# A change to a kernel

A Trainium2 kernel in raw Bass. Each change is traced through the code before it is run; then its result is given, and at the end why.

## The inputs

From the reference program:

~~~python
D_MODEL = 1024
BATCH = 1
SEQ = 256
DEPTH = 2
N_MEM = 256
D_MIX = D_MODEL
HGRN_DK = 128
HGRN_DV = 128
HGRN_WIDTH = D_MIX // 2
HGRN_HEADS = HGRN_WIDTH // HGRN_DV
HGRN_KW = HGRN_HEADS * HGRN_DK
FOX_DH = 64
FOX_WIDTH = D_MIX - HGRN_WIDTH
FOX_HEADS = FOX_WIDTH // FOX_DH
CHUNK = 64
Q_BLOCK = 128
D_FF = 2816
CROSS_HEADS = 4
CROSS_DH = D_MODEL // CROSS_HEADS
EPS = 1e-6
N_IN = 2 * HGRN_KW + 2 * HGRN_WIDTH + 3 * FOX_WIDTH + FOX_HEADS
SB_HEADS = 4
SB_HEAD_DIM = 64
RET_HEADS = 4
RET_QK_DIM = 64
RET_V_DIM = 128
RET_CHUNK = 128
ROPE_BASE = 10000.0
POOL_GROUPS = 4
POOL_GROUP_DIM = 64
POOL_WINDOWS = (2, 4, 8, 16)
N_BRANCHES = 3
SB_W = SB_HEADS * SB_HEAD_DIM
RET_QK_W = RET_HEADS * RET_QK_DIM
RET_V_W = RET_HEADS * RET_V_DIM
POOL_W = POOL_GROUPS * POOL_GROUP_DIM
SPLITS = (SB_W, SB_W, SB_W, RET_QK_W, RET_QK_W, RET_V_W, RET_V_W, POOL_W, N_BRANCHES * D_MODEL)
D_IN = SB_W * 3 + RET_QK_W * 2 + RET_V_W * 2 + POOL_W + N_BRANCHES * D_MODEL
def setup_inputs(seed=0):
    out = dict(first_inputs(seed))
    for name, value in second_inputs(seed + 1).items():
        if name != "x":
            out[name + "_2"] = value
    return out
def setup_inputs(seed=0):
    import zlib
    import numpy as np
    out = dict(_drawn_inputs(seed))
    spreads = {}
    factors = {'cross_norm': 6.251,
     'mem_norm': 3.914,
     'g_ffn1_2': 4.267,
     'pool_scale_2': 21.243,
     'g_ffn2_2': 35.432,
     'g_final_2': 23.091,
     'g_mix_2': 4.209}
    for name, (base, spread) in spreads.items():
        noise = np.random.default_rng([zlib.crc32(name.encode()), seed]).standard_normal(out[name].shape)
        drawn = base * np.exp(spread * noise) if base else spread * noise
        out[name] = __import__('jax').numpy.asarray(drawn.astype(out[name].dtype))
    for name, factor in factors.items():
        out[name] = (out[name] * factor).astype(out[name].dtype)
    return out
~~~

## The kernel

This version passes the check below. Parts that the changes do not touch are left out, as marked.

~~~python
from contextlib import ExitStack
import numpy as np
import concourse.bass as bass
from concourse import mybir
F32 = mybir.dt.float32
F32R = mybir.dt.float32r
I32 = mybir.dt.int32
ALU = mybir.AluOpType
ACT = mybir.ActivationFunctionType
AX = mybir.AxisListType.X
P = 128
SEQ, DM, DFF, DEPTH = 256, 1024, 2816, 2
TB = SEQ // P
# ... lines 14 to 29 left out
A_K = A_IN + 15
A_V = A_K + 4
A_OUT = A_V + 4
# ... lines 33 to 52 left out
X_HEADS, X_D = 8, 64
C_HEADS, C_D = 4, 256
PIECES = 2 * TB
# ... lines 56 to 59 left out
TABLES = (dict(level=128 * len(LEVELS), reset=256, fox_mask=384, ones=256),
          dict(neg_later=128, neg_ones=128, strict=128, cos=64, sin=64, decay=1024, pool=1536))
CONST_AT = {name: (sum(list(t.values())[:n]), cols) for t in TABLES for n, (name, cols) in enumerate(t.items())}
N_CONST = max(sum(t.values()) for t in TABLES)
def constants():
    c = np.zeros((2, P, N_CONST), np.float32)
    def part(name):
        at, cols = CONST_AT[name]
        return c[0 if name in TABLES[0] else 1][:, at:at + cols]
    i = np.arange(P)
    s, t = i[:, None], i[None, :]
    for n, m in enumerate(LEVELS):
# ... lines 72 to 78 stand in the diff
    part("strict")[:] = s < t
    half = 32
    freq = np.float32(10000.0) ** (-np.arange(half, dtype=np.float32) / half)
    ang = np.arange(SEQ, dtype=np.float32)[:, None] * freq[None, :]
    for name, f in (("cos", np.cos), ("sin", np.sin)):
        part(name)[:] = f(ang).reshape(TB, P, half).transpose(1, 0, 2).reshape(P, TB * half)
    for h, head in enumerate(HEAD_ORDER):
        g = np.log(1.0 - 2.0 ** (-5.0 - head))
        for o in range(2):
            d = t + o * P - s
            w = np.where(d >= 0, np.exp(np.maximum(d, 0) * g), 0.0) * 64 ** -0.5
            part("decay")[:, (h * 2 + o) * P:(h * 2 + o + 1) * P] = w
    for n, win in enumerate(POOL_WINDOWS):
        for m, (sb, tb) in enumerate(((0, 0), (0, 1), (1, 1))):
            S, T = s + sb * P, t + tb * P
            count = np.minimum(T + 1, win)
            w = ((S <= T) & (S > T - win)) / count - (S == T)
            part("pool")[:, (n * 3 + m) * P:(n * 3 + m + 1) * P] = w
    return c[0], c[1], np.eye(P, dtype=np.float32)
def build(nc, x, mem, gains, table_a, table_b, eye, lb, out_norm, f_bias, w_pool, pool_scale, W, out):
    with ExitStack() as ctx:
        def sb(name, shape, dt=F32):
            return ctx.enter_context(nc.sbuf_tensor(name, shape, dt))
        def sem(name):
            return ctx.enter_context(nc.semaphore(name))
        raw = sb("raw", [P, RING, 4, 512])
        whi = sb("whi", [P, RING, 4, 512], F32R)
        wlo = sb("wlo", [P, RING, 4, 512], F32R)
        xres = sb("xres", [P, TB, DM])
        xn = sb("xn", [P, TB, DM])
        hT = sb("hT", [P, KT, 2, TB, P], F32R)
        hT_hi, hT_lo = (hT[:, :, v].rearrange("p k t c -> p t k c") for v in range(2))
        gain = sb("gain", [P, DM])
        silu_g = sb("silu_g", [P, TB, 256])
        prod = sb("prod", [P, TB, 256])
        aT_hi = sb("aT_hi", [P, 2, TB, P], F32R)
        aT_lo = sb("aT_lo", [P, 2, TB, P], F32R)
        ident = sb("ident", [P, P])
        cst = sb("cst", [P, N_CONST])
        stat = sb("stat", [P, 2, 3, TB])
        lbt = sb("lbt", [P, DEPTH, H_HEADS])
        lbw = sb("lbw", [P, 3, H_HEADS])
# ... lines 121 to 127 stand in the diff
        fbias = sb("fbias", [8, DEPTH])
        wpool = sb("wpool", [64, DEPTH, 4, 64])
        wpool_l = sb("wpool_l", [64, 4, 64])
        pscale = sb("pscale", [P, DEPTH, 2])
        sst = sb("sst", [P, 5, 16])
        hst = sb("hst", [P, 3, 8])
        arena = sb("arena", [P, 18432])
# ... lines 135 to 141 left out
        (memx_, zf, hq, hk, hv, hg, fq, fk, fv, cum, tmp1, tmp2, lev2, att, attx, fpT, fcs) = take(
            2048, *[1024] * 11, 2048, 1024, 512, 512, 1024)
        memx = memx_.rearrange("p (t d) -> p t d", t=TB)
        fsc, fp = lev2[:, 0:1024], lev2[:, 1024:2048]
# ... lines 146 to 149 left out
        fin = sst[:, 0, :]
        ones_row, busy = prod[0:1, 0, 0:P], lev2[:, 0:P]
        GAIN_BANKS = (1, 3)
        LAST_ORDER = (0, 2, 1, 3)
# ... lines 154 to 160 stand in the diff
        HEAD_BANKS = ((0, 2), (5, 6))
        Q_BANKS = ((4, 5), (1, 3))
        CROSS_TURN = ((1, 3), (4, 7))
        KV_BANKS = ((4, 1), (0, 4), (1, 0), (4, 1))
# ... lines 165 to 168 left out
        ps = ctx.enter_context(nc.psum_tensor("ps", [P, 8, 512], F32))
        ACC, G, TR = 0, 4, 6
# ... lines 171 to 209 left out
        turn_lo = sem("turn_lo")
# ... lines 211 to 220 left out
        sstep = sem("sstep")
        lb_abs, lb_sp = sem("lb_abs"), sem("lb_sp")
        att_zero, h_sp, h_gate, h_sp2 = sem("att_zero"), sem("h_sp"), sem("h_gate"), sem("h_sp2")
        h_key, h_query, h_inv = sem("h_key"), sem("h_query"), sem("h_inv")
# ... lines 225 to 231 stand in the diff
        r_rot, r_turn, r_kT, r_score, r_dec, r_out, r_sq, r_sum, r_rms, r_y, r_yT, r_hi, r_lo = (
            sem(f"r_{n}") for n in ("rot", "turn", "kT", "score", "dec", "out", "sq", "sum", "rms", "y", "yT", "hi", "lo"))
        s_score, s_sp, s_fail, s_after, s_sum, s_exp, s_w, s_out, s_hi, s_lo = (
            sem(f"s_{n}") for n in ("score", "sp", "fail", "after", "sum", "exp", "w", "out", "hi", "lo"))
# ... lines 236 to 272 left out
            def step(ins):
                count[0] += 1
                ins.then_inc(done, 1)
                eng.wait_ge(done, base + count[0])
# ... lines 277 to 279 left out
        def _(sp):
# ... lines 281 to 285 left out
            def cols(a, b_):
                def parts(slot):
                    v = slot.rearrange("p k (t n) -> p k t n", t=2)
                    return [(v[:, :, t, :], src.rearrange("(k p) n -> p k n", p=P)) for t, src in enumerate((a, b_))]
# ... lines 290 to 295 left out
            def ffn(b, l, off, e):
                wg, wu, wd = W[b, e, "gate"], W[b, e, "up"], W[b, e, "down"]
                def gate_up(off, c, step):
                    for k in range(2):
                        if b == l == off == 0:
# ... lines 301 to 304 left out
                            for half in range(2):
                                at = k * 512 + half * 256
                                for t, w in enumerate((wg, wu)):
# ... lines 308 to 324 left out
            for l in range(DEPTH):
                ffn(0, l, A_FFN1, 0)
                w = W["w_in"]
                for n, c0 in enumerate((1536, 512, 0, None, 2048, 2560, 3072, 1024)):
# ... lines 329 to 359 left out
        def _(pool):
            pool.dma_start(ident[:, :], eye).then_inc(ident_loaded, 16)
            for l in range(DEPTH):
# ... lines 363 to 366 left out
                pool.wait_ge(h_cum, l + 1)
# ... lines 368 to 380 left out
                pool.tensor_tensor(o3, o3, hst[:, 2, :].unsqueeze(2).broadcast_to([P, 8, P]), ALU.mult).then_inc(pstep, 1)
                pool.wait_ge(pstep, 2 * l + 1)
                pool.tensor_tensor(o3, o3, onorm_l[:, :].unsqueeze(1).broadcast_to([P, 8, P]), ALU.mult).then_inc(pstep, 1)
# ... lines 384 to 392 left out
        def _(act):
# ... lines 394 to 406 left out
            def squares(src, n, add=None, junk=(sq_junk[:, 0:DM], sq_junk[:, DM:2 * DM])):
                st = stat[:, 1 if add is None else 0]
                for t in range(TB):
                    if add is not None:
                        act.wait_ge(x_ready, PIECES * add + 2 + t + 1)
# ... lines 412 to 414 left out
            def block_squares(n, add, t):
                act.wait_ge(x_ready, PIECES * add + 2 + t + 1)
# ... lines 417 to 449 left out
            def next_gain(b, n, T):
                act.wait_ge(xn_ready, PIECES * (xn_no(b, T) + 1))
                act.dma_start(gain[:, :], gains[n + 1:n + 2, :].broadcast_to([P, DM])).then_inc(gain_loaded, 16)
# ... lines 453 to 458 left out
            def row_out(r, bank=TR):
                act.wait_ge(row_made, r + 1)
                act.activation(rms_row, ps[:, bank, 0:SEQ], ACT.Copy).then_inc(row_ready, 1)
            def ffn(b, l, off, e, T, n, add):
# ... lines 463 to 473 left out
                def up_low(step, u, c=0):
                    wait_unit(act, b, l, u, c)
                    act.wait_ge(act_lo, FF_STEPS * f + step)
                    act.activation(prod[:, :, :], ps[:, G + 2:G + 4, SEQ:2 * SEQ], ACT.Copy).then_inc(up_rest, 1)
# ... lines 478 to 504 left out
                if (b, l, e) == (0, DEPTH - 1, 1):
                    act.wait_ge(xn_ready, PIECES * (T + 1))
                    act.dma_start(final_gain, gains[n + 1:n + 2, :].broadcast_to([P, DM])).then_inc(final_gain_loaded, 16)
                    act.dma_start(gain[:, :], gains[n + 2:n + 3, :].broadcast_to([P, DM])).then_inc(gain_loaded, 16)
# ... lines 509 to 546 left out
            def banks_out(b, l, u, banks, dst):
                wait_unit(act, b, l, u + 1)
                for n, bank in enumerate(banks):
# ... lines 550 to 556 left out
            for l in range(DEPTH):
# ... lines 558 to 591 left out
                for h in range(H_HEADS):
                    apart = act.activation(lev2[:, h * SEQ:(h + 1) * SEQ], tmp2[:, h * SEQ:(h + 1) * SEQ], ACT.Abs, bias=lb_l[:, 2, h:h + 1])
# ... lines 594 to 597 left out
                for h in range(H_HEADS):
                    act.activation(hk[:, h * SEQ:(h + 1) * SEQ], hk[:, h * SEQ:(h + 1) * SEQ], ACT.Exp, scale=-1.0,
# ... lines 600 to 632 left out
                split_hi(0, l, A_K + 3)
                act.wait_ge(h_sum, l + 1)
                act.activation(hst[:, 1, :], hst[:, 0, :], ACT.Sqrt, scale=1.0 / H_D, bias=EPS).then_inc(h_rms, 1)
                def fox_exp(h):
# ... lines 637 to 643 stand in the diff
                    last.then_inc(a_prob, 1)
                def fox_pT(h):
                    act.wait_ge(a_turn, l * X_HEADS + h + 1)
                    if h >= 2:
                        act.wait_ge(a_out, l * X_HEADS + h - 1)
                    act.activation(fp_t[h % 2], ps[:, G + 1, 0:384], ACT.Copy).then_inc(a_pT, 1)
                fox_exp(0)
                fox_exp(1)
# ... lines 652 to 674 stand in the diff
                split_hi(0, l, A_OUT + 1)
                banks_out(0, l, A_V + 2, KV_BANKS[3], hv)
                turn_out(T3, (2, 3))
                split_hi(0, l, A_OUT + 2)
# ... lines 679 to 690 left out
                def cross_exp(h):
# ... lines 692 to 694 left out
                    for t in range(TB):
                        i, at = 2 * h + t, h % 2 * 512 + t * SEQ
                        last = act.activation(fp[:, at:at + SEQ], ps[:, TR + h % 2, t * SEQ:(t + 1) * SEQ], ACT.Exp,
                                              bias=sst[:, 1, i:i + 1], accum_out=sst[:, 2, i:i + 1])
# ... lines 699 to 721 left out
            for l in range(DEPTH):
# ... lines 723 to 749 left out
                for i, what in enumerate(plan):
# ... lines 751 to 761 left out
                    if i == 3:
                        for t in range(TB):
                            act.wait_ge(r_turn, l * TB + t + 1)
                            act.activation(qk_rT.rearrange("p (k t c) -> p k t c", k=4, t=TB)[:, :, t, :],
                                           ps[:, TR + t, :].rearrange("p (k c) -> p k c", k=4), ACT.Copy).then_inc(r_kT, 1)
# ... lines 767 to 774 left out
                    if i == 9:
# ... lines 776 to 779 left out
                        act.activation(hst[:, 1, :], hst[:, 0, :], ACT.Sqrt, scale=1.0 / P, bias=EPS).then_inc(r_rms, 1)
# ... lines 781 to 795 left out
        def _(pe):
# ... lines 797 to 814 left out
            def turn_piece(b, T, i, banks=(TR, TR + 1)):
                h, t = divmod(i, 2)
                pe.wait_ge(xn_ready, PIECES * xn_no(b, T) + i + 1)
                if h:
                    pe.wait_ge(turn_lo, PIECES * T + i - 1)
# ... lines 820 to 822 left out
            def wait_piece(T, k0, t):
                pe.wait_ge(turn_lo, PIECES * T + k0 // 2 + t + 1)
# ... lines 825 to 863 left out
            def wide_unit(b, l, off, c, k0, first, last, gate_first=False):
# ... lines 865 to 867 left out
                for n0, n1 in ((0, 2), (2, 4)) if gate_first else ((0, 4),):
# ... lines 869 to 873 left out
                    for n, k in tiles:
                        mm = pe.matmul(ps[:, G + n, 0:SEQ], wlo[:, s, k, n * P:(n + 1) * P], both[k][:, 0:SEQ], start=False, stop=last and k == 3,
                                       skip_group_check=True)
# ... lines 877 to 941 left out
            def row(r, n, bank=TR):
                pe.wait_ge(inv_ready, n + 1)
                for t in range(TB):
                    mm = pe.transpose(ps[:, bank, t * P:(t + 1) * P], stat[:, 0, 2, t:t + 1].broadcast_to([P, P]), ident[:, :])
                mm.then_inc(row_made, 1)
            def ffn(b, l, off, e, T, n, T_next=None):
                f = ffn_no(b, l, e)
                r = row_no(b, l, (0, ROWS[b] - 1)[e])
                def turn_act():
                    pe.wait_ge(prod_ready, PRODS * f + TB)
                    for k in range(2):
                        for t in range(TB):
                            mm = pe.transpose(ps[:, ACC + 1, (2 * k + t) * P:(2 * k + t + 1) * P], prod[:, t, k * P:(k + 1) * P], ident[:, :])
                    mm.then_inc(act_turned, 1)
                def down(off, c, step, first, last):
                    lhs = from_hT(4) if last else lambda k: (aT_hi[:, k], aT_lo[:, k])
# ... lines 958 to 989 left out
            for l in range(DEPTH):
                T0, T1, T2, T3, T4, T5, T6 = (turn_no(0, l, j) for j in range(7))
# ... lines 992 to 1020 left out
                def turn_memory():
                    wait_taken(pe, 0, l, 5)
                    for i in (0, 1):
                        turn_piece(0, T2, i, MEM_BANKS[0])
# ... lines 1025 to 1028 left out
                for i, features in enumerate((False, True, True, None, True, True, False, False)):
                    if features is not None:
                        if i == 1:
                            pe.wait_ge(tables_loaded, 32)
                        if i == 5:
                            pe.wait_ge(f_logit, l + 1)
# ... lines 1035 to 1039 left out
                    s = slot_of(0, l, A_GATES)
                    wait_weights(0, l, A_GATES)
                    for k in range(KT):
                        cols = slice(k // 4 * 8, k // 4 * 8 + 8)
# ... lines 1044 to 1064 stand in the diff
                        pe.wait_ge(a_pT, l * X_HEADS + h)
                    for k in range(3):
                        mm = pe.transpose(ps[:, G + 1, k * P:(k + 1) * P], fp[:, h % 2 * 384 + k * P:h % 2 * 384 + (k + 1) * P], ident[:, :])
                    mm.then_inc(a_turn, 1)
                def fox_out(h):
                    pe.wait_ge(a_pT, l * X_HEADS + h + 1)
# ... lines 1071 to 1082 stand in the diff
                        fox_turn(j - 2)
                def hgrn_out():
                    for i in (2, 3):
                        if i == 2:
                            wait_taken(pe, 0, l, 6)
                        turn_piece(0, T2, i, MEM_BANKS[1])
# ... lines 1089 to 1103 left out
                features_unit(0, l, A_K, 0, KV_BANKS[0], True, False, T2, {1: hgrn_out, 3: slot(0)})
                features_unit(0, l, A_K + 1, 4, KV_BANKS[0], False, True, T2, {1: slot(1), 3: slot(2)})
                features_unit(0, l, A_K + 2, 0, KV_BANKS[1], True, False, None, {1: slot(3), 3: slot(4)}, free(7))
                features_unit(0, l, A_K + 3, 4, KV_BANKS[1], False, True, None, {1: slot(5), 3: slot(6)})
                tokens_unit(0, l, A_V, 0, 0, KV_BANKS[2], True, False, then=(slot(7), slot(8)), before_second=free(8))
                tokens_unit(0, l, A_V + 1, 0, 4, KV_BANKS[2], False, True, then=(slot(9), slot(10)))
                tokens_unit(0, l, A_V + 2, 0, 0, KV_BANKS[3], True, False, then=(None, turn_mixed), before_second=free(9))
                tokens_unit(0, l, A_V + 3, 0, 4, KV_BANKS[3], False, True)
                pe.wait_ge(xn_ready, PIECES * (T3 + 1))
                output(0, l, A_OUT, T3, T_next=T4, taken=10)
                def cross_score(h):
# ... lines 1115 to 1119 left out
                    q, k_ = (hg, fq)[h // 2], (zf, hq)[h // 2]
                    for t in range(TB):
                        for k in range(2):
                            at = (2 * (h % 2) + k) * SEQ
                            mm = pe.matmul(ps[:, TR + h % 2, t * SEQ:(t + 1) * SEQ], q[:, at + t * P:at + (t + 1) * P], k_[:, at:at + SEQ],
                                           start=(k == 0), stop=(k == 1))
                    mm.then_inc(c_score, 1)
                def cross_turn(h):
# ... lines 1128 to 1130 left out
                    for n in range(4):
                        mm = pe.transpose(ps[:, G, n * P:(n + 1) * P], fp[:, h % 2 * 512 + n * P:h % 2 * 512 + (n + 1) * P], ident[:, :])
# ... lines 1133 to 1170 left out
            for l in range(DEPTH):
                T0, T1, T2, T3 = (turn_no(1, l, j) for j in range(4))
                ffn(1, l, B_FFN1, 0, T0, norm_no(1, l, 0), T1)
                def rotated_turn():
                    for t in range(TB):
                        pe.wait_ge(r_rot, l * TB + t + 1)
                        for k in range(4):
                            mm = pe.transpose(ps[:, TR + t, k * P:(k + 1) * P], qk_rot[:, t * 512 + k * P:t * 512 + (k + 1) * P], ident[:, :])
# ... lines 1179 to 1274 left out
        def _(dve):
            dve.sem_inc(lo_ready, CREDIT)
            def split_lo(b, l, off, c=0, cols=512):
                s = slot_of(b, l, off)
                dve.wait_ge(hi_ready, unit(b, l, off, c) + 1)
                dve.tensor_tensor(wlo[:, s, :, 0:cols], raw[:, s, :, 0:cols], whi[:, s, :, 0:cols].bitcast(F32),
                                  ALU.subtract).then_inc(lo_ready, 1)
            def first_split_lo(u, half):
                for at in FIRST_PARTS[u, half]:
                    dve.wait_ge(*((hi_ready, u + 1) if at.stop == 4 else (first_hi, FIRST_COUNT[u, at.start])))
                    dve.tensor_tensor(wlo[:, u, at, :], raw[:, u, at, :], whi[:, u, at, :].bitcast(F32),
                                      ALU.subtract).then_inc(lo_ready if at.stop == 4 else first_lo, 1)
# ... lines 1287 to 1303 left out
            def joint_inverse(n):
                dve.wait_ge(sq_sum, 2 * n + 2)
                step(dve.tensor_scalar(stat[:, 0, 0, :], stat[:, 0, 0, :], EPS * DM, None, ALU.add))
                dve.scalar_tensor_tensor(out=stat[:, 1, 0, :], in0=stat[:, 0, 0, :], scalar=EPS, in1=stat[:, 1, 0, :],
                                         op0=ALU.mult, op1=ALU.add).then_inc(both_sums, 1)
# ... lines 1309 to 1317 left out
            def turn_out(T, pieces, banks=(TR, TR + 1)):
                for i in pieces:
# ... lines 1320 to 1322 left out
                    dve.tensor_tensor(at(hT_lo), ps[:, banks[t], :].rearrange("p (k c) -> p k c", k=4), at(hT_hi).bitcast(F32), ALU.subtract).then_inc(turn_lo, 1)
            def add(b, l, j, i, off, factor):
# ... lines 1325 to 1329 left out
                dve.scalar_tensor_tensor(out=piece(xres, i), in0=ps[:, ACC + 2 * t + h, :],
                                         scalar=stat[:, 0, 2, t:t + 1] if factor is None else factor, in1=piece(xres, i),
                                         op0=ALU.mult, op1=ALU.add).then_inc(x_ready, 1)
# ... lines 1333 to 1352 left out
            def ffn(b, l, off, e, T, n):
# ... lines 1354 to 1359 left out
                def first_rest():
                    dve.wait_ge(act_hi, FF_STEPS * f + 1)
                    dve.tensor_tensor(aT_lo[:, :, :, :], ps[:, ACC + 1, :].rearrange("p (k t c) -> p k t c", k=2, t=TB),
                                      aT_hi[:, :, :, :].bitcast(F32), ALU.subtract).then_inc(act_lo, 1)
                def sums(stp, u, c=0, gate_first=False):
# ... lines 1365 to 1368 left out
                    dve.tensor_reduce(silu_g[:, :, :], ps[:, G:G + 2, :].rearrange("p n (v c) -> p n c v", v=2), AX, ALU.add).then_inc(gate_sum, 1)
                    dve.wait_ge(row_ready, row_no(b, l, (0, ROWS[b] - 1)[e]) + 1)
                    dve.wait_ge(gate_sum, WIDE * f + stp)
                    dve.tensor_tensor(silu_g[:, :, :], silu_g[:, :, :], rms_row.unsqueeze(1).broadcast_to([P, 2, SEQ]), ALU.mult).then_inc(gate_scaled, 1)
                    dve.wait_ge(up_rest, WIDE * f + stp)
                    dve.tensor_tensor(prod[:, :, :], ps[:, G + 2:G + 4, 0:SEQ], prod[:, :, :], ALU.add).then_inc(up_sum, 1)
# ... lines 1375 to 1379 left out
                def rest(stp, hi=aT_hi, lo=aT_lo):
                    dve.wait_ge(act_hi, FF_STEPS * f + stp + 1)
                    dve.tensor_tensor(lo[:, :, :, :], prod[:, :, :].rearrange("p k (t c) -> p k t c", t=TB),
                                      hi[:, :, :, :].bitcast(F32), ALU.subtract).then_inc(act_lo, 1)
# ... lines 1384 to 1433 left out
            def last_output(off):
                seen, acc = PIECES * add_no(1, DEPTH, -1), (PIECES - 1) * acc_no(1, DEPTH - 1, ADDS[1] - 1)
                dve.wait_ge(gain_loaded, 16 * norm_no(1, DEPTH, 0))
                for n, i in enumerate(LAST_ORDER):
# ... lines 1438 to 1442 left out
                    dve.scalar_tensor_tensor(out=piece(xres, i), in0=ps[:, ACC + 2 * t + h, :], scalar=stat[:, 0, 2, t:t + 1], in1=piece(xres, i),
                                             op0=ALU.mult, op1=ALU.add).then_inc(x_ready, 1)
                    if n == PIECES - 1:
                        dve.wait_ge(last_sum, 2)
                        dve.tensor_scalar(fin[:, 4:5], fin[:, 2:3], 1.0 / DM, EPS, ALU.mult, ALU.add).then_inc(last_bias, 1)
# ... lines 1448 to 1463 left out
            def head_norm(squares, o, summed, rooted):
                dve.tensor_reduce(hst[:, 0, :], squares.rearrange("p (g c) -> p g c", g=8), AX, ALU.add).then_inc(summed, 1)
                dve.wait_ge(*rooted)
                step(dve.reciprocal(hst[:, 2, :], hst[:, 1, :]))
                o3 = o.rearrange("p (g c) -> p g c", g=8)
                step(dve.tensor_tensor(o3, o3, hst[:, 2, :].unsqueeze(2).broadcast_to([P, 8, P]), ALU.mult))
# ... lines 1470 to 1477 left out
            for l in range(DEPTH):
# ... lines 1479 to 1488 left out
                    scaled_out(0, l, hybrid(i), HYBRID_PAIRS[i], row_no(0, l, 1), [(dst, scale)])
                dve.wait_ge(loaded, N_LOADS * 16)
                dve.wait_ge(tables_loaded, 32)
                dve.memset(ln_lb[:, 0, :], MASKED)
# ... lines 1493 to 1499 stand in the diff
                inverse(norm_no(0, l, 2), 1)
                dve.wait_ge(gain_loaded, 16 * norm_no(0, l, 2) + 16)
                for i in range(PIECES):
                    dve.scalar_tensor_tensor(out=piece(xn, i), in0=piece(memx, i), scalar=stat[:, 1, 2, i % 2:i % 2 + 1],
# ... lines 1504 to 1508 left out
                dve.scalar_tensor_tensor(out=ln_lb[:, 1, :], in0=lbw[:, 0, :], scalar=0.0, in1=lbw[:, 1, :], op0=ALU.min, op1=ALU.subtract)
                step(dve.scalar_tensor_tensor(out=lbw[:, 2, :], in0=lbw[:, 0, :], scalar=0.0, in1=lbw[:, 1, :], op0=ALU.max, op1=ALU.add))
# ... lines 1511 to 1514 left out
                dve.tensor_tensor(lb_l[:, 2, :], lb_l[:, 1, :], lb_l[:, 0, :], ALU.subtract)
                dve.wait_ge(h_sp, l + 1)
                dve.scalar_tensor_tensor(out=hk, in0=zf, scalar=0.0, in1=tmp1, op0=ALU.max, op1=ALU.add)
                dve.scalar_tensor_tensor(out=tmp2, in0=zf, scalar=0.0, in1=tmp1, op0=ALU.min, op1=ALU.subtract).then_inc(h_gate, 1)
                dve.wait_ge(h_gate, l + 1)
                def head(m, h):
                    return m[:, h * SEQ:(h + 1) * SEQ]
                for h in range(H_HEADS):
                    last = dve.tensor_scalar(head(zf, h), head(tmp2, h), lb_l[:, 1, h:h + 1], lb_l[:, 0, h:h + 1], ALU.add, ALU.max)
# ... lines 1524 to 1529 left out
                dve.tensor_tensor(fcs_f, ps[0:8, TR, 0:SEQ], rms_row[0:8, :], ALU.mult).then_inc(f_logit, 1)
                dve.wait_ge(f_logit, l + 1)
                step(dve.tensor_scalar(fcs_f, fcs_f, fbias[:, l:l + 1], None, ALU.add))
# ... lines 1533 to 1535 left out
                step(dve.tensor_tensor(zf, zf, lev2[:, 0:1024], ALU.add))
                for h in range(H_HEADS):
                    last = dve.tensor_tensor_scan(head(cum, h), con("reset"), head(zf, h), 0.0, ALU.mult, ALU.add)
                last.then_inc(h_cum, 1)
# ... lines 1540 to 1546 left out
                def keep(n):
                    bank = ACC + 2 * (n % 2)
                    if n == 0:
                        dve.wait_ge(att_zero, l + 1)
                        dve.copy_predicated(att.rearrange("p (g c) -> p g c", c=P),
                                            ident[:, :].bitcast(I32).unsqueeze(1).broadcast_to([P, 8, P]),
# ... lines 1553 to 1556 left out
                    dve.copy_predicated(att.rearrange("p (g b c) -> p g b c", g=8, c=2 * m)[:, :, :, m:2 * m],
                                        con("level", (n - 1) * P, P).bitcast(I32).rearrange("p (b c) -> p b c", c=2 * m)[:, :, m:2 * m].unsqueeze(1).broadcast_to([P, 8, B, m]),
                                        ps[:, bank:bank + 2, :].rearrange("p a (g b c) -> p (a g) b c", g=4, c=2 * m)[:, :, :, m:2 * m]).then_inc(lev_kept, 1)
                split_lo(0, l, U + 10)
                projected(4, fq, X_D ** -0.5)
# ... lines 1562 to 1573 stand in the diff
                held = {0: U + 12, 1: U + 13, 3: U + 14, 5: A_K}
                for n in range(NL):
                    decayed(n)
                    if n + 1 < NL:
# ... lines 1578 to 1581 left out
                    if n == 1:
                        projected(5, fk)
# ... lines 1584 to 1595 left out
                dve.tensor_reduce(hst[:, 0, :], tmp1.rearrange("p (g c) -> p g c", g=8), AX, ALU.add).then_inc(h_sum, 1)
                split_lo(0, l, A_K + 3)
                def fox_max(h):
                    at = h % 2 * 384
                    dve.wait_ge(a_score, l * X_HEADS + h + 1)
                    if h >= 2:
# ... lines 1602 to 1623 stand in the diff
                dve.wait_ge(xn_ready, PIECES * T3 + 2)
                for t in range(TB):
                    dve.tensor_tensor(xn[:, t, 512:1024].rearrange("p (h d) -> p h d", h=X_HEADS),
                                      ps[:, ACC + 2 + t, :].rearrange("p (h d) -> p h d", h=X_HEADS),
                                      sst[:, 4, :].rearrange("p (h t) -> p t h", t=TB)[:, t, :].unsqueeze(2).broadcast_to([P, X_HEADS, X_D]),
# ... lines 1629 to 1643 left out
                def queries(i, dst):
                    wait_unit(dve, 0, l, A_Q + 2 * i + 1)
                    dve.wait_ge(row_ready, row_no(0, l, 2) + 1)
                    for n, bank in enumerate(Q_BANKS[i]):
                        last = dve.scalar_tensor_tensor(
                            out=dst[:, n * 512:(n + 1) * 512].rearrange("p (f c) -> p f c", c=SEQ), in0=ps[:, bank, :].rearrange("p (f c) -> p f c", c=SEQ),
                            scalar=C_D ** -0.5, in1=rms_row.unsqueeze(1).broadcast_to([P, 2, SEQ]), op0=ALU.mult, op1=ALU.mult)
                    last.then_inc(feat_out, 1)
                def cross_max(h):
                    dve.wait_ge(c_score, l * C_HEADS + h + 1)
                    step(dve.tensor_reduce(sst[:, 0, 2 * h:2 * h + 2], ps[:, TR + h % 2, :].rearrange("p (t c) -> p t c", t=TB), AX, ALU.max))
                    dve.tensor_scalar(sst[:, 1, 2 * h:2 * h + 2], sst[:, 0, 2 * h:2 * h + 2], -1.0, None, ALU.mult).then_inc(c_max, 1)
                def heads_out(half):
                    dve.wait_ge(c_out, l * C_HEADS + 2 * half + 2)
                    step(dve.reciprocal(sst[:, 4, 4 * half:4 * half + 4], sst[:, 2, 4 * half:4 * half + 4]))
                    for t in range(TB):
                        dve.tensor_tensor(piece(xn, 2 * half + t).rearrange("p (h d) -> p h d", d=C_D),
                                          ps[:, HEAD_BANKS[half][t], :].rearrange("p (h d) -> p h d", d=C_D),
                                          sst[:, 4, 4 * half:4 * half + 4].rearrange("p (h t) -> p t h", t=TB)[:, t, :].unsqueeze(2).broadcast_to([P, 2, C_D]),
# ... lines 1663 to 1668 left out
                queries(1, fq)
# ... lines 1670 to 1682 left out
            for l in range(DEPTH):
# ... lines 1684 to 1697 left out
                for t, tmp in enumerate((st1, st3)):
                    xx = qk_r[:, t * 512:(t + 1) * 512].rearrange("p (h d) -> p h d", h=8)
                    x1, x2 = xx[:, :, 0:32], xx[:, :, 32:64]
                    cos, sin = (con(n, t * 32, 32).unsqueeze(1).broadcast_to([P, 8, 32]) for n in ("cos", "sin"))
# ... lines 1702 to 1706 left out
                for t, q in enumerate(parts):
                    rot = qk_rot[:, t * 512:(t + 1) * 512].rearrange("p (h d) -> p h d", h=8)
                    dve.tensor_tensor(rot[:, :, 0:32], q[0], q[1], ALU.subtract)
                    dve.tensor_tensor(rot[:, :, 32:64], q[2], q[3], ALU.add).then_inc(r_rot, 1)
# ... lines 1711 to 1718 left out
                dve.scalar_tensor_tensor(out=st2, in0=zs, scalar=0.0, in1=st1, op0=ALU.min, op1=ALU.subtract)
                step(dve.scalar_tensor_tensor(out=st3, in0=zs, scalar=0.0, in1=st1, op0=ALU.max, op1=ALU.add))
# ... lines 1721 to 1736 left out
                dve.tensor_tensor(st2, st2, ps[:, 0:3, :].rearrange("p a c -> p (a c)"), ALU.add).then_inc(s_sum, 1)
# ... lines 1738 to 1747 left out
                dve.tensor_tensor(hT_lo[:, :, 0:2, :].rearrange("p t k c -> p k t c"), ps[:, 3, :].rearrange("p (k t c) -> p k t c", k=2, t=TB),
                                  hT_hi[:, :, 0:2, :].rearrange("p t k c -> p k t c").bitcast(F32), ALU.subtract).then_inc(s_lo, 1)
                for t in range(TB):
                    dve.wait_ge(r_hi, l * TB + t + 1)
                    dve.tensor_tensor(hT_lo[:, t, 2:6, :], ps[:, G + t, :].rearrange("p (k c) -> p k c", k=4),
                                      hT_hi[:, t, 2:6, :].bitcast(F32), ALU.subtract).then_inc(r_lo, 1)
# ... lines 1754 to 1780 left out
                for i in range(PIECES):
# ... lines 1782 to 1790 left out
                    dve.tensor_tensor(piece(xn, i), piece(xn, i), piece(br_tmp.rearrange("p (t d) -> p t d", t=TB), i), ALU.add).then_inc(xn_ready, 1)
# ... lines 1792 to 1810 left out
    for names, last in zip(NORM_ORDER, ("final_norm", "g_final_2")):
# ... lines 1812 to 1832 left out
~~~

## The check

Each version is built for the chip and then run in the instruction-level simulator with its race detector on. The run must end, and the outputs must be finite and agree with the reference within bounds. A version can fail by a data race, a semaphore race, a deadlock, NaN or inf, wrong values, a read of memory that it has not written, or a refusal by the build. The simulator fills memory that was never written with NaN and refuses most reads of bytes that still belong to an earlier tile.

## Change 1, to the kernel above

~~~diff
--- before.py
+++ after.py
@@ -72,7 +72,7 @@
         part("level")[:, n * P:(n + 1) * P] = (s // (2 * m) == t // (2 * m)) & (s % (2 * m) < m) & (t % (2 * m) >= m)
     part("reset")[:] = (np.arange(SEQ) % P != 0)[None, :]
     causal = np.where(t <= s, 0.0, MASKED)
-    part("fox_mask")[:] = np.concatenate([causal, np.zeros((P, P)), causal], 1)
+    part("fox_mask")[:] = np.concatenate([np.zeros((P, P)), causal, causal], 1)
     part("ones")[:] = 1.0
     part("neg_later")[:] = -(s > t).astype(np.float32)
     part("neg_ones")[:] = -1.0
@@ -121,7 +121,7 @@
         lb_l = sb("lb_l", [P, 3, H_HEADS])
         onorm_l = sb("onorm_l", [P, H_D])
         pscale_l = sb("pscale_l", [P, 2])
-        head_row = sb("head_row", [8, 8], F32R)
+        head_row = sb("head_row", [P, 8], F32R)
         ln_lb = sb("ln_lb", [P, DEPTH, H_HEADS])
         ln_1mlb = sb("ln_1mlb", [P, DEPTH, H_HEADS])
         onorm = sb("onorm", [P, DEPTH, H_D])
@@ -154,7 +154,9 @@
         FIRST_PARTS = {(0, 0): (slice(0, 2),), (0, 1): (slice(2, 3), slice(3, 4)), (1, 0): (slice(0, 2),), (1, 1): (slice(2, 4),)}
         FIRST_COUNT = {(0, 0): 1, (0, 2): 2, (1, 0): 3}
         fcs_f, fcs_c, fcs_t = (fcs[0:8, a:a + 256] for a in (0, 256, 768))
-        gate_hi, gate_lo = (m[0:8, :, :, :].rearrange("p k t c -> p (k t c)")[:, 0:384] for m in (aT_hi, aT_lo))
+        gate = aT_hi[:, :, :, :].rearrange("p k t c -> p (k t c)")[:, 0:SEQ]
+        GATE_HI, GATE_LO = ((slice(a, a + 8), slice(a + 64, a + 72)) for a in (0, 32))
+        FOX_AT = ((0, SEQ, P), (1, 0, SEQ))
         fp_t = (fpT[:, 0:384], attx[:, 0:384])
         MEM_BANKS = ((4, 5), (6, 7))
         cp_t = (att[:, 0:512], att[:, 512:1024])
@@ -225,7 +227,7 @@
         lev_diff, lev_exp, lev_ready, lev_prod, lev_kept = (sem(f"lev_{n}") for n in ("diff", "exp", "ready", "prod", "kept"))
         h_out, h_sq, h_sum, h_rms = sem("h_out"), sem("h_sq"), sem("h_sum"), sem("h_rms")
         f_abs, f_sp, f_cum = (sem(f"f_{n}") for n in ("abs", "sp", "cum"))
-        f_logit, h_cum = sem("f_logit"), sem("h_cum")
+        f_logit, f_heads, h_cum = sem("f_logit"), sem("f_heads"), sem("h_cum")
         a_score, a_masked, a_max, a_prob, a_turn, a_pT, a_out = (
             sem(f"a_{n}") for n in ("score", "masked", "max", "prob", "turn", "pT", "out"))
         c_score, c_max, c_prob, c_turn, c_pT, c_out = (sem(f"c_{n}") for n in ("score", "max", "prob", "turn", "pT", "out"))
@@ -637,7 +639,7 @@
                     act.wait_ge(a_max, l * X_HEADS + h + 1)
                     if h >= 2:
                         act.wait_ge(a_turn, l * X_HEADS + h - 1)
-                    for t, a, w in ((0, 0, P), (1, P, 2 * P)):
+                    for t, a, w in FOX_AT:
                         i, at = 2 * h + t, h % 2 * 384 + a
                         last = act.activation(fp[:, at:at + w], fsc[:, at:at + w], ACT.Exp,
                                               bias=sst[:, 1, i:i + 1], accum_out=sst[:, 2, i:i + 1])
@@ -652,23 +654,23 @@
                 banks_out(0, l, A_K, KV_BANKS[0], zf)
                 fox_pT(0)
                 fox_exp(2)
+                fox_pT(1)
                 split_hi(0, l, A_V)
-                fox_pT(1)
                 fox_exp(3)
+                fox_pT(2)
                 split_hi(0, l, A_V + 1)
-                fox_pT(2)
+                fox_pT(3)
                 fox_exp(4)
-                fox_pT(3)
                 fox_exp(5)
                 banks_out(0, l, A_K + 2, KV_BANKS[1], hq)
                 fox_pT(4)
+                fox_pT(5)
                 fox_exp(6)
+                fox_exp(7)
                 split_hi(0, l, A_V + 2)
-                fox_pT(5)
-                fox_exp(7)
                 fox_pT(6)
+                fox_pT(7)
                 split_hi(0, l, A_V + 3)
-                fox_pT(7)
                 banks_out(0, l, A_V, KV_BANKS[2], hk)
                 split_hi(0, l, A_OUT)
                 turn_out(T3, (0, 1))
@@ -1044,21 +1046,22 @@
                         mm = split_product(ps[0:8, TR, 0:SEQ].rearrange("p (t c) -> p t c", t=TB), whi[:, s, k % 4, cols], wlo[:, s, k % 4, cols],
                                            hT_hi[:, :, k, :], hT_lo[:, :, k, :], k == 0, k == KT - 1)
                     mm.then_inc(unit_done, 1)
-                def fox_score(h):
-                    r, j, o = h % 2 * 64, h // 2, ps[:, TR + h % 2, 0:384]
-                    if h == 0:
+                def fox_scores(p):
+                    if p == 0:
                         pe.wait_ge(f_cum, l + 1)
                         wait_taken(pe, 0, l, 4)
-                    if h < 2:
-                        pe.wait_ge(turn_lo, PIECES * T2 + 3 + h)
+                        pe.wait_ge(turn_lo, PIECES * T2 + 4)
                     else:
-                        pe.wait_ge(a_masked, l * X_HEADS + h - 1)
-                    q, k = fq[r:r + 64, j * SEQ:(j + 1) * SEQ], fk[r:r + 64, j * SEQ:(j + 1) * SEQ]
-                    sel = head_row[:, h:h + 1].broadcast_to([8, P])
-                    pe.matmul(o, sel, gate_hi, start=True, stop=False, skip_group_check=True)
-                    pe.matmul(o, sel, gate_lo, start=False, stop=False, skip_group_check=True)
-                    pe.matmul(o[:, 0:P], q[:, 0:P], k[:, 0:P], start=False, stop=True, skip_group_check=True)
-                    pe.matmul(o[:, P:384], q[:, P:SEQ], k, start=False, stop=True, skip_group_check=True).then_inc(a_score, 1)
+                        pe.wait_ge(a_masked, l * X_HEADS + 2 * p)
+                    heads = [(ps[:, TR + n, :], slice(64 * n, 64 * n + 64)) for n in range(2)]
+                    at = slice(p * SEQ, (p + 1) * SEQ)
+                    for n, (o, r) in enumerate(heads):
+                        pe.matmul(o.rearrange("p (t c) -> p t c", t=TB), head_row[r, 2 * p + n:2 * p + n + 1].broadcast_to([64, P]),
+                                  gate[r].unsqueeze(1).broadcast_to([64, TB, SEQ]), start=True, stop=False, skip_group_check=True)
+                    for o, r in heads:
+                        pe.matmul(o[:, 0:SEQ], fq[r, at][:, P:SEQ], fk[r, at], start=False, stop=True, skip_group_check=True)
+                    for o, r in heads:
+                        pe.matmul(o[:, SEQ:384], fq[r, at][:, 0:P], fk[r, at][:, 0:P], start=False, stop=True, skip_group_check=True).then_inc(a_score, 1)
                 def fox_turn(h):
                     pe.wait_ge(a_prob, l * X_HEADS + h + 1)
                     if h:
@@ -1071,12 +1074,12 @@
                     v = [fv[:, t * 512 + h * 64:t * 512 + (h + 1) * 64] for t in range(TB)]
                     o = [ps[:, ACC + 2 + t, h * 64:(h + 1) * 64] for t in range(TB)]
                     p = [fp_t[h % 2][:, n * P:(n + 1) * P] for n in range(3)]
-                    pe.matmul(o[0], p[0], v[0], start=True, stop=True)
-                    pe.matmul(o[1], p[1], v[0], start=True, stop=False)
-                    pe.matmul(o[1], p[2], v[1], start=False, stop=True).then_inc(a_out, 1)
+                    pe.matmul(o[0], p[2], v[0], start=True, stop=True)
+                    pe.matmul(o[1], p[0], v[0], start=True, stop=False)
+                    pe.matmul(o[1], p[1], v[1], start=False, stop=True).then_inc(a_out, 1)
                 def fox(j):
-                    if j < X_HEADS:
-                        fox_score(j)
+                    if j < X_HEADS and j % 2 == 0:
+                        fox_scores(j // 2)
                     if j >= 3:
                         fox_out(j - 3)
                     if 2 <= j < X_HEADS + 2:
@@ -1493,7 +1496,9 @@
                 dve.memset(ln_1mlb[:, 0, :], 0.0)
                 if l == 0:
                     dve.wait_ge(ident_loaded, 16)
-                    dve.tensor_copy(head_row[:, :], ident[0:8, 0:8])
+                    dve.tensor_reduce(hst[:, 0, :], ident[:, :].rearrange("p (b c) -> p c b", b=4)[:, 0:8, :], AX, ALU.add).then_inc(f_heads, 1)
+                    dve.wait_ge(f_heads, 1)
+                    dve.tensor_copy(head_row[:, :], hst[:, 0, :])
                 step(dve.tensor_tensor(lbw[:, 0, :], lbt[:, 1, :], lbt[:, 0, :], ALU.subtract))
                 absolute(lbw[:, 1, :], lbw[:, 0, :]).then_inc(lb_abs, 1)
                 split_lo(0, l, U + 4)
@@ -1562,12 +1567,11 @@
                 dve.wait_ge(f_sp, l + 1)
                 step(dve.scalar_tensor_tensor(out=fcs_f, in0=fcs_f, scalar=0.0, in1=fcs_t, op0=ALU.min, op1=ALU.subtract))
                 step(dve.tensor_tensor_scan(fcs_c, con("ones", rows=8), fcs_f, 0.0, ALU.mult, ALU.add))
-                blocks = ((slice(0, P), fcs_c[:, 0:P]), (slice(P, 384), fcs_c))
-                for at, c in blocks:
-                    last = dve.tensor_scalar(gate_hi[:, at], c, -1.0, None, ALU.mult)
+                for at in GATE_HI:
+                    last = dve.tensor_scalar(gate[at], fcs_c, -1.0, None, ALU.mult)
                 step(last)
-                for at, c in blocks:
-                    last = dve.scalar_tensor_tensor(out=gate_lo[:, at], in0=c, scalar=-1.0, in1=gate_hi[:, at].bitcast(F32), op0=ALU.mult, op1=ALU.subtract)
+                for at in GATE_LO:
+                    last = dve.scalar_tensor_tensor(out=gate[at], in0=fcs_c, scalar=-1.0, in1=gate[GATE_HI[0]].bitcast(F32), op0=ALU.mult, op1=ALU.subtract)
                 last.then_inc(f_cum, 1)
                 split_lo(0, l, U + 11)
                 dve.wait_ge(h_key, H_HEADS * (l + 1))
@@ -1602,22 +1606,23 @@
                         dve.wait_ge(a_prob, l * X_HEADS + h - 1)
                     dve.tensor_tensor(fsc[:, at:at + 384], ps[:, TR + h % 2, 0:384], con("fox_mask"), ALU.add).then_inc(a_masked, 1)
                     dve.wait_ge(a_masked, l * X_HEADS + h + 1)
-                    dve.tensor_reduce(sst[:, 0, 2 * h:2 * h + 1], fsc[:, at:at + P], AX, ALU.max)
-                    step(dve.tensor_reduce(sst[:, 0, 2 * h + 1:2 * h + 2], fsc[:, at + P:at + 384], AX, ALU.max))
+                    for t, a, w in FOX_AT:
+                        last = dve.tensor_reduce(sst[:, 0, 2 * h + t:2 * h + t + 1], fsc[:, at + a:at + a + w], AX, ALU.max)
+                    step(last)
                     dve.tensor_scalar(sst[:, 1, 2 * h:2 * h + 2], sst[:, 0, 2 * h:2 * h + 2], -1.0, None, ALU.mult).then_inc(a_max, 1)
                 fox_max(0)
                 dve.wait_ge(h_rms, l + 1)
                 dve.reciprocal(hst[:, 2, :], hst[:, 1, :]).then_inc(h_inv, 1)
                 fox_max(1)
                 fox_max(2)
+                fox_max(3)
                 split_lo(0, l, A_V)
-                fox_max(3)
-                split_lo(0, l, A_V + 1)
                 fox_max(4)
                 fox_max(5)
+                split_lo(0, l, A_V + 1)
                 fox_max(6)
+                fox_max(7)
                 split_lo(0, l, A_V + 2)
-                fox_max(7)
                 split_lo(0, l, A_V + 3)
                 dve.wait_ge(a_out, X_HEADS * (l + 1))
                 step(dve.reciprocal(sst[:, 4, :], sst[:, 2, :]))
~~~

### Trace

1. The hunks, in order.
- `fox_mask`: blocks reordered from [causal, 0, causal] to [0, causal, causal], still 384 columns.
- `head_row`: [8,8] becomes [P,8], F32R.
- `gate_hi`/`gate_lo` (rows 0:8 of `aT_hi` and `aT_lo`) become one `gate` = `aT_hi` [128, 256]. Adds `GATE_HI` rows 0:8 and 64:72, `GATE_LO` rows 32:40 and 96:104, and `FOX_AT`.
- New semaphore `f_heads`.
- ACT: `fox_exp` uses `FOX_AT`; the `fox_pT`, `fox_exp` and `split_hi` calls are reordered.
- PE: `fox_score(h)` becomes `fox_scores(p)` for a pair, on banks 6 and 7; `fox_out` is re-indexed; `fox(j)` scores only on even j.
- DVE: `head_row` is built through `hst`; the gate is written to four row groups; `fox_max` uses `FOX_AT`; the `split_lo` calls are reordered.

2. Layout. The bank holds `o[:, 0:SEQ]` = query block 1 against keys 0:256, and `o[:, SEQ:384]` = query block 0 against keys 0:128. The mask over those columns is zeros for (q1,k0), causal for (q1,k1) and causal for (q0,k0). `FOX_AT = ((0, SEQ, P), (1, 0, SEQ))` maps t=0 to 256:384 and t=1 to 0:256, and maxima, exponent sums and biases all use it. Transposed pieces are p[0]=(q1,k0), p[1]=(q1,k1), p[2]=(q0,k0). `fox_out` forms o[0]=p[2]·v0 and o[1]=p[0]·v0+p[1]·v1. The values agree.

3. Does the selector pick the right gate row? `ident[...].rearrange("p (b c) -> p c b", b=4)[:, 0:8, :]` is [128,8,4]. Its sum over b is 1 where p mod 32 equals c, for c below 8. For head h = 2p+n, column h over rows 64n..64n+63 has ones at 64n+h and 64n+32+h. Those are a `GATE_HI` row and a `GATE_LO` row. The sum is hi+lo = -cum[h], as the two old matmuls gave. The moving operand repeats the 256 columns twice, so columns 256:384 receive keys 0:128, as needed. Columns 384:512 get values that nothing in `fox_max` reads.

4. Do zeros of the selector meet NaN in rows 8:32, 40:64 and so on of `gate`? `aT_hi` is written on all partitions in the preceding FFN: `first_rest` and `rest` read `aT_hi[:, :, :, :]` after `act_hi`. The rows are finite FFN values, and zero times finite is zero. PE consumed those tiles in FFN1, so the ACT writes are ordered before its new read. A later ACT write of `aT_hi` follows `fox_pT(7)`, whose `a_turn` comes after the last scores in PE order. Closed.

5. Gate writes. In `for at in GATE_HI`, input is `fcs_c` on partitions 0:8 and output starts at 0 or 64. In `GATE_LO`, in0 and in1 (`gate[GATE_HI[0]]`) both start in quadrant 0 and only the output moves to 32 or 96. The Trainium skill warns about two SBUF inputs in different quadrants on VectorE; that is not the case here. `step(last)` waits on the second hi write, and the in-order queue puts the first behind it. `last.then_inc(f_cum, 1)` follows the last lo write, and PE waits `f_cum >= l+1`. Closed.

6. `head_row` build: the `tensor_reduce` into `hst[:, 0, :]` increments `f_heads`; `dve.wait_ge(f_heads, 1)` precedes the copy. It runs once, at l=0, after `ident_loaded`. Later writes of `hst` come from the same DVE, long after. PE sees `head_row` through `f_cum`. No second increment can meet that wait.

7. Score matmuls. Stationary is [64,128], moving is [64,2,256] = 512 columns, one bank of fp32. Head n uses partitions 64n.. and bank 6+n, so each bank is written by one row tile. The Trainium skill says that different row tiles must not access one PSUM bank at the same time; here they have different banks. `start=True` clears the whole bank and sets all 512 columns; the two `start=False` matmuls then add on 0:256 and 256:384. Interleaving with the other bank disturbs no bits. Matmuls complete in program order, so the `a_score` increment on each head's last matmul covers its group.

8. Bank reuse. `fox_scores(1)` waits `a_masked >= 2`, so heads 0 and 1 are both read; p=3 waits for 6. For p=0 the wait is `turn_lo` +4, where head 0 formerly needed +3. Could this block? Pieces 2 and 3 are turned in `hgrn_out` at position 1, before slot 0 at position 3. On DVE, no `turn_out` for T2 stands among the printed lines from the `h_sum` reduce through the fox calls, and old head 1 needed +4 for `fox_max(1)`. It is therefore before the `h_sum` reduce and `split_lo(0, l, A_K + 3)`. On ACT the printed run from `split_hi(0, l, A_K + 3)` to `fox_exp(1)` has none either. Hence +4 arrives without unit A_K finishing.

9. Queues by hand at l=0. PE: s0 scores(0); s2 scores(1), turn 0; s3 out 0, turn 1; s4 scores(2), out 1, turn 2; s5 out 2, turn 3; s6 scores(3), out 3, turn 4; s7 out 4, turn 5; s8 out 5, turn 6; s9 out 6, turn 7; s10 out 7.
- s2 needs `a_masked` 2 and `a_prob` 1: of the fox calls on PE, max 0, max 1 and exp 0 depend only on scores(0). A_K+1 finishes; ACT passes `banks_out(A_K)`, pT0, exp2.
- pT1 needs turn 1 at s3, which needs `a_pT` 1 and `a_prob` 2: met. s4 needs `a_masked` 4: DVE runs max 2 and max 3 before `split_lo(A_V)`, with `a_prob` 2 at most. Then out 1 needs pT1, met.
- ACT then runs `split_hi(A_V)`, exp3, pT2 (turn 2, s4), `split_hi(A_V+1)`. If the ring has three slots, these need A_K+1 and A_K+2 done, and both are. The value of RING is in left-out lines.
- pT3 needs turn 3 (s5) and `a_out` 2: met. exp4 and exp5 need max 4 and max 5, which need `split_lo(A_V)` (already hi-split), scores(2), and `a_prob` 3 and 4: met.
- `banks_out(A_K+2)` needs A_K+3 done, which comes before s6; s6 needs `a_masked` 6, pT3 and exp4, all earlier on ACT. Met.
- pT4 needs turn 4. pT5 needs turn 5 at s7 in A_V, whose weights are split before max 6. It needs pT4 and `a_prob` 6: met by exp5. `free(8)` can only concern earlier evacuations.
- exp6 and exp7 need max 6 and 7, from scores(3), `a_prob` 5 and 6: met. pT6 needs turn 6 (s8: pT5, exp6). pT7 needs turn 7 at s9 in A_V+1 (pT6, exp7), with hi and lo already split. `split_hi(A_V+3)` comes after and A_V+1 does not need it.
No cycle appears.

10. Buffer reuse after reordering: `fp` half h%2 is guarded by `a_turn >= h-1`, `fp_t` by `a_out >= h-1`, `fsc` by `a_prob >= h-1`, and bank 5 by `a_pT`. These are counts on heads, unaffected by the call order. Layer 1 adds 8 to each base.

11. Operand legality: the stationary broadcast with step 0 was already used; the F32R matmul on rows 64:128 is new. The Trainium skill lets a row tile start at 0/32/64/96 to match the operand's start partition and names no exception for this dtype. Some builder risk remains.

12. Weighing: no fault was found. The riskiest access is the 64-row read of `gate`, including leftover FFN rows; it is closed by the zeros of `head_row` and the full writes of `aT_hi`. The paired scores are closed by `pe.wait_ge(a_masked, l * X_HEADS + 2 * p)`. The forecast is a pass.

Verdict before the run: it passes the check (chance of passing: 85 in 100).

### Result

The version passed the check. It also gave the right result on a Trainium2 chip.

## Why change 1 passed

A near version deadlocked:

~~~text
DeadlockException: Deadlock detected!
simulate(): machine quiescent with 50 timeline(s) still parked — deadlock:
  core 0 I-11759: parked on SemWait { wait: SyncWait { sync_type: semaphore, id: 130, ant_name: Some("hi_ready"), wait_mode: sem_ge_imm, wait_value: Some(53), wait_reg: None }, receive_overhead_ns: 7 }
  core 0 I-1231: parked on SemWait { wait: SyncWait { sync_type: semaphore, id: 185, ant_name: Some("a_max"), wait_mode: sem_ge_imm, wait_value: Some(3), wait_reg: None }, receive_overhead_ns: 4 }
[cut]
~~~

From that version to this one:

~~~diff
--- before.py
+++ after.py
@@ -655,21 +655,21 @@
                 fox_pT(0)
                 fox_exp(2)
+                fox_pT(1)
                 split_hi(0, l, A_V)
-                fox_pT(1)
                 fox_exp(3)
+                fox_pT(2)
                 split_hi(0, l, A_V + 1)
-                fox_pT(2)
+                fox_pT(3)
                 fox_exp(4)
-                fox_pT(3)
                 fox_exp(5)
                 banks_out(0, l, A_K + 2, KV_BANKS[1], hq)
                 fox_pT(4)
+                fox_pT(5)
                 fox_exp(6)
+                fox_exp(7)
                 split_hi(0, l, A_V + 2)
-                fox_pT(5)
-                fox_exp(7)
                 fox_pT(6)
+                fox_pT(7)
                 split_hi(0, l, A_V + 3)
-                fox_pT(7)
                 banks_out(0, l, A_V, KV_BANKS[2], hk)
                 split_hi(0, l, A_OUT)
@@ -1615,13 +1615,13 @@
                 dve.reciprocal(hst[:, 2, :], hst[:, 1, :]).then_inc(h_inv, 1)
                 fox_max(1)
-                split_lo(0, l, A_V)
                 fox_max(2)
                 fox_max(3)
-                split_lo(0, l, A_V + 1)
+                split_lo(0, l, A_V)
                 fox_max(4)
                 fox_max(5)
-                split_lo(0, l, A_V + 2)
+                split_lo(0, l, A_V + 1)
                 fox_max(6)
                 fox_max(7)
+                split_lo(0, l, A_V + 2)
                 split_lo(0, l, A_V + 3)
                 dve.wait_ge(a_out, X_HEADS * (l + 1))
~~~

The easiest place to break is the order of the two in-order queues, ACT and DVE. `split_lo` waits on `hi_ready`, which `split_hi` on ACT appears to raise, and `fox_exp(h)` waits on `a_max` from `fox_max(h)` on DVE.

In the near version DVE runs `fox_max(1)`, then `split_lo(0, l, A_V)`, then `fox_max(2)`. ACT runs `fox_exp(2)` before `split_hi(0, l, A_V)`. DVE therefore waits for a split behind `fox_exp(2)`, and ACT waits for a maximum behind `split_lo`.

The message fits. I-1231 waits for `a_max` 3, which is `l * X_HEADS + h + 1` with l=0 and h=2. I-11759 waits for `hi_ready` 53, likely the A_V split; the message names neither call.

The passing version puts `fox_max(2)` and `fox_max(3)` before `split_lo(0, l, A_V)`. The kernel before the change also ran `fox_max(2)` first. The near order holds a second such cycle: `split_lo(0, l, A_V + 2)` stands before `fox_max(6)`, while ACT reaches its `split_hi` after `fox_exp(6)`. Now `fox_max(7)` and `fox_exp(7)` both precede that split.

The rule comes from the code's waits and the skill pages' strict FIFO for ScalarE and VectorE.

The trace in hindsight. The forecast was right. Step 9 decided it: "DVE runs max 2 and max 3 before `split_lo(A_V)`", with A_V's high split behind exp2 on ACT; its slots and counts recount correctly.

Step 6 is false in "Later writes of `hst` come from the same DVE": ACT writes `hst[:, 1, :]` with the `Sqrt`. Printed later writes of row 0, which the new code uses, are on DVE, behind the wait of the `step` that follows the copy, so its conclusion stands.

Step 9's "all earlier on ACT" is false for `a_masked` 6: DVE raises it in `fox_max(5)`, behind `split_lo(0, l, A_V)` and the wait on exp3's `a_prob`. Both are met by then, so the conclusion stands. Step 9's three ring slots were a guess. Step 8's turn of T2 on ACT and DVE, and step 4's writers of `aT_hi`, rest on left-out lines. The pass settles step 11's builder doubt and shows that +4 arrives; the separate chip run gave the right result.

To carry over. When work is regrouped across in-order engine queues, list for each `split_lo` the calls ahead of its `split_hi` on ACT, and check that the DVE work they wait on stands before that `split_lo`.
